# A change to a kernel

A Trainium2 kernel in raw Bass. Each change is traced through the code before it is run; then its result is given, and at the end why.

## The inputs

From the reference program:

~~~python
D_MODEL = 1024
BATCH = 1
SEQ = 256
DEPTH = 2
ATTN_HEADS = 8
HEAD_DIM = 64
ATTN_WIDTH = ATTN_HEADS * HEAD_DIM
CONV_WIDTH = D_MODEL - ATTN_WIDTH
CONV_K = 3
ROPE_DIM = HEAD_DIM // 4
ROPE_THETA = 500000.0
DILATED_PAIRS = ((128, 1), (512, 4), (2048, 16))
SSM_GROUP = 16
SSM_GROUPS = D_MODEL // SSM_GROUP
SSM_STATE = 64
D_FF = ((8 * D_MODEL // 3 + 255) // 256) * 256
N_EXPERTS = 8
TOP_K = 2
D_FF_EXPERT = 7 * D_MODEL // 2
RMS_EPS = 1e-6
N_EVEN = (DEPTH + 1) // 2
N_ODD = DEPTH // 2
EVEN_SPLITS = (ATTN_WIDTH, 2 * ATTN_WIDTH, 3 * ATTN_WIDTH,
               3 * ATTN_WIDTH + CONV_WIDTH, 3 * ATTN_WIDTH + 2 * CONV_WIDTH)
kernel_name = 'hybrid_dilated_conv_s5_moe_trunk'
~~~

The reference program's inputs, by name, type and shape:

~~~text
x: float32 [1, 256, 1024]
c: float32 [1, 1024]
positions: int32 [1, 256]
mod_w: float32 [2, 1024, 6144]
mod_b: float32 [2, 6144]
norm_mix_g: float32 [2, 1024]
norm_ffn_g: float32 [2, 1024]
ev_w_in: float32 [1, 1024, 3072]
ev_conv_w: float32 [1, 3, 512]
ev_w_out: float32 [1, 1024, 1024]
ffn_w_gate: float32 [1, 1024, 2816]
ffn_w_up: float32 [1, 1024, 2816]
ffn_w_down: float32 [1, 2816, 1024]
ssm_a_re: float32 [1, 64, 64]
ssm_a_im: float32 [1, 64, 64]
ssm_log_step: float32 [1, 64]
ssm_b_re: float32 [1, 64, 64, 16]
ssm_b_im: float32 [1, 64, 64, 16]
ssm_c_re: float32 [1, 64, 16, 64]
ssm_c_im: float32 [1, 64, 16, 64]
ssm_d: float32 [1, 1024]
glu_w: float32 [1, 1024, 2048]
glu_b: float32 [1, 2048]
moe_router_w: float32 [1, 1024, 8]
moe_router_b: float32 [1, 8]
moe_w_gate: float32 [1, 8, 1024, 3584]
moe_w_up: float32 [1, 8, 1024, 3584]
moe_w_down: float32 [1, 8, 3584, 1024]
final_norm_g: float32 [1024]
~~~

## The kernel

This version passes the check below. Parts that the changes do not touch are left out, as marked.

~~~python
from contextlib import ExitStack
import numpy as np
import concourse.bass as bass
from concourse import mybir
ALU = mybir.AluOpType
ACT = mybir.ActivationFunctionType
AX = mybir.AxisListType
F32 = mybir.dt.float32
I32 = mybir.dt.int32
P = 128
D = 1024
T = 256
NC = D // P
# ... lines 14 to 16 left out
D_FFE = 3584
EXPERTS = 8
FB = 256
FF_UNITS = D_FF // FB
ROUND = 512
ROUNDS = D_FFE // ROUND
BLK = 32
LEAST = 2
SLOT = 128
UPTO = [min(8 * (e + 1), 14 + 2 * e) if e else 8 for e in range(EXPERTS)]
MOST = UPTO[-1]
GATHERS = MOST * BLK // SLOT
GATHERED = [-(-n * BLK // SLOT) for n in UPTO]
GATHER_AT = [range(GATHERED[e - 1] if e else 0, GATHERED[e]) for e in range(EXPERTS)]
GU, DN = 2, 1
STEP = GU + DN
PAIRS = ROUNDS * EXPERTS * STEP
assert T <= 8 * BLK and MOST == 2 * T // BLK + LEAST * (EXPERTS - 2)
GROUPS, GCH, STATES = 64, 16, 64
LB = P // GCH
KB = T // LB
# ... lines 38 to 40 left out
RING = 14
PIECE = 2048
W_IN, W_OUT, SSM, GLU = 12, 4, 3 * BATCHES, 8
MORE, MORE_AT = 2, EXPERTS * STEP
# ... lines 45 to 50 left out
C_ID, C_ROT, C_ONE, C_TRI, C_BIAS, C_IOTA, C_REV, C_INV = 0, 240, 368, 496, 624, 1008, 1136, 1152
C_EPS, C_QUAD = 1153, 1154
C_THR, C_E1, C_E32, C_SID = 1155, 1161, 1169, 1185
C_SEL = 1213
C_ALL = 1341
K_C, K_MODB, K_GAIN, K_CONV, K_D, K_GLUB, K_ARE, K_AIM, K_LS, K_RB, K_RW = 0, 8, 104, 144, 156, 164, 180, 212, 244, 276, 292
# ... lines 57 to 59 left out
def two_pi_parts():
    full = 2 * np.pi
    first = 6.28125
# ... lines 63 to 66 left out
    at = {}
# ... lines 68 to 72 left out
        for kind, i, s in at[n]:
# ... lines 74 to 90 left out
def pair_plan():
    plan, last, queue = [], {}, list(range(RING // 2))
    for n in range(PAIRS):
        if n < RING // 2:
            s = n
        elif MORE_AT <= n < MORE_AT + MORE:
            s = RING // 2 + n - MORE_AT
            queue.append(s)
        else:
            s = queue.pop(0)
            queue.append(s)
        plan.append((s, last.get(s)))
# ... lines 103 to 108 stand in the diff
    return 16 * sum(parts(m) for m in range(n % RING, n + 1, RING))
# ... lines 110 to 116 stand in the diff
            return ctx.enter_context(nc.sbuf_tensor(name, [P, cols], dt))
        def sem(name):
            return ctx.enter_context(nc.semaphore(name))
# ... lines 120 to 132 stand in the diff
        modc = sb("modc", 96)
        acol = sb("acol", 4 * NC)
# ... lines 135 to 140 stand in the diff
        def resid(k):
            return A if k < 2 else B
        def scratch(k):
            return B if k < 2 else A
        ident = consts[:, C_ID:C_ID + P]
        rot = consts[:, C_ROT:C_ROT + P]
        ones = consts[:, C_ONE:C_ONE + P]
        tri = consts[:, C_TRI:C_TRI + P]
        att_bias = consts[:, C_BIAS:C_BIAS + 384]
# ... lines 150 to 155 left out
        def take(n):
            nonlocal o
            o += n
            assert o <= 10240
            return work[:, o - n:o]
# ... lines 161 to 181 left out
        xs = xz[:, 0:2048].rearrange("p (r t k) -> p r t k", r=2, k=KB)
        U4 = ust.rearrange("p (i s k) -> p i s k", i=4, k=KB)
        gT = zbuf.rearrange("p (c t) -> p c t", c=NC)
        sig = ust
        hg = arena[:, 0:MOST * 256]
        h_tm, sel, places, spread = more[:, 0:2048], more[:, 2048:3840], more[:, 3840:4736], more[:, 4736:5760]
        o = 0
# ... lines 189 to 204 stand in the diff
        def part(k, which):
            at = 48 * (k // 2) + 24 * (k % 2) + 8 * which
            return modc[:, at:at + 8]
        ssm = [ssm_par[:, i * 512:(i + 1) * 512].rearrange("p (t c) -> p t c", c=GCH) for i in range(4)]
        b_re, b_im, c_re, c_im = ssm
        cond_late = ssm_par[:, 0:NC * 32]
        cond_row = acc[:, 6144:6144 + D]
        mod_piece = arena[:, 14336:14336 + PIECE]
# ... lines 213 to 216 left out
        ring_full = [sem(f"ring_full{s}") for s in range(RING)]
        cond_moved, cond_row_loaded, cond_row_ready = sem("cond_moved"), sem("cond_row_loaded"), sem("cond_row_ready")
        mod_piece_full, mod_piece_done = sem("mod_piece_full"), sem("mod_piece_done")
        piece_done = sem("piece_done")
        (cols_loaded, x_loaded, tables_loaded, ssm_loaded, dve_step, pos_loaded,) = [sem(n) for n in "cols_loaded x_loaded tables_loaded ssm_loaded dve_step pos_loaded".split()]
        (act_step, pool_step, cond_exp, cond_ready, dt_ready,) = [sem(n) for n in "act_step pool_step cond_exp cond_ready dt_ready".split()]
        (decay_arg, mag_ready, angle_ready, sines_ready, powers_ready,) = [sem(n) for n in "decay_arg mag_ready angle_ready sines_ready powers_ready".split()]
        (reversed_ready, squares_ready, sumsq_ready, rms_ready, norm_ready, h_ready,) = [sem(n) for n in "reversed_ready squares_ready sumsq_ready rms_ready norm_ready h_ready".split()]
        (x_updated, mod_taken, proj_act, proj_dve, rope_psum,) = [sem(n) for n in "x_updated mod_taken proj_act proj_dve rope_psum".split()]
        (rope_ready, u_padded, scores_ready, masked_ready, negmax_ready,) = [sem(n) for n in "rope_ready u_padded scores_ready masked_ready negmax_ready".split()]
        (exp_ready, probs_ready, pt_psum, pt_ready, pv_ready,) = [sem(n) for n in "exp_ready probs_ready pt_psum pt_ready pv_ready".split()]
        (attn_out, conv_out, gate_act, hid_ready, bsm_ready,) = [sem(n) for n in "attn_out conv_out gate_act hid_ready bsm_ready".split()]
        (ct_ready, cz_ready, param_psum, param_evac, bt_spilled,) = [sem(n) for n in "ct_ready cz_ready param_psum param_evac bt_spilled".split()]
        (ct_spilled, kc_spilled, kc_zeroed, u_turned, u_ready, v_ready,) = [sem(n) for n in "ct_spilled kc_spilled kc_zeroed u_turned u_ready v_ready".split()]
        (xs_ready, xz_zeroed) = [sem(n) for n in "xs_ready xz_zeroed".split()]
        (y_laid, yd_ready, gelu_ready, sig_ready,) = [sem(n) for n in "y_laid yd_ready gelu_ready sig_ready".split()]
        (logits_turned, logits_taken, logits_ready, htm_psum, htm_ready, picked_ready, gap_ready,) = [sem(n) for n in "logits_turned logits_taken logits_ready htm_psum htm_ready picked_ready gap_ready".split()]
# ... lines 234 to 241 stand in the diff
        def expert_at(rnd, e):
            return (rnd * EXPERTS + e) * STEP
        def pair_slot(n):
            s = PAIR_PLAN[n][0]
            if s < RING // 2:
                return ring[:, 2 * s * PIECE:(2 * s + 2) * PIECE]
            s -= RING // 2
            return more[:, 2 * s * PIECE:(2 * s + 2) * PIECE]
        def pair_sem(n):
            s = PAIR_PLAN[n][0]
            return ring_full[2 * s] if s < RING // 2 else (more_full0, more_full1)[s - RING // 2]
        def pair_full(n):
# ... lines 254 to 259 stand in the diff
            return PS[:, 3, n * P:(n + 1) * P]
        def blocks_upto(eng, experts=range(EXPERTS)):
            return [eng.value_load(items[0:1, e:e + 1], min_val=LEAST * (e + 1), max_val=UPTO[e]) for e in experts]
        block = ctx.enter_context(nc.Block())
        @block.sync
        def _(sp):
            def load(n, src):
                if n >= RING:
                    sp.wait_ge(piece_done, n - RING + 1)
                sp.dma_start(slot(n), src).then_inc(ring_full[n % RING], 16)
            for n in range(DENSE):
                load(n, dense_in[n])
            sp.wait_ge(bt_spilled, 16 * BATCHES)
            for q in range(BATCHES):
                load(DENSE + q, ssm_scr[q])
            sp.wait_ge(kc_zeroed, 16 * BATCHES)
            sp.wait_ge(kc_spilled, 16 * BATCHES)
            for q in range(BATCHES):
                n = DENSE + BATCHES + q
                sp.wait_ge(piece_done, n - RING + 1)
                for b in range(LB):
                    lag = GCH * (LB - 1 - b)
                    sp.dma_start(slot(n)[:, 256 * b:256 * (b + 1)], kc_scr[q, lag:lag + P, :]).then_inc(ring_full[n % RING], 16)
            for q in range(BATCHES):
                if q == 0:
                    sp.wait_ge(ct_spilled, 16 * BATCHES)
# ... lines 286 to 290 left out
            def load_pair(n):
                sp.dma_start(pair_slot(n), expert_in[n]).then_inc(pair_sem(n), 16)
            for n in range(RING // 2):
                sp.wait_ge(piece_done, 1 + max(m for m in range(PRE) if m % RING in (2 * n, 2 * n + 1)))
                load_pair(n)
            sp.wait_ge(items_ready, 1)
            upto = blocks_upto(sp)
            for n in range(RING // 2, PAIRS):
                prior = PAIR_PLAN[n][1]
                if prior is None:
                    sp.wait_ge(e_gather, GATHERS)
                    sp.wait_ge(spread_psum, 1)
                else:
                    step, k = divmod(prior, STEP)
# ... lines 305 to 310 stand in the diff
        def _(pe):
            used = [0]
            def piece():
                n = used[0]
# ... lines 315 to 319 left out
            def sums(k, bank):
                for cp in range(4):
                    pe.wait_ge(squares_ready, 4 * k + cp + 1)
                    for c in (2 * cp, 2 * cp + 1):
                        mm = pe.matmul(PS[:, bank, 0:T], ones, scratch(k)[:, c, :], start=(c == 0), stop=(c == NC - 1))
                mm.then_inc(sumsq_ready, 1)
# ... lines 326 to 333 left out
            def spin(n, bank):
                for _ in range(n):
                    pe.matmul(PS[:, bank, 0:T], ident, consts[:, 0:T], start=True, stop=True)
# ... lines 337 to 395 left out
            def attend(h):
# ... lines 397 to 401 left out
                pe.matmul(PS[r0:r0 + 64, bank, 0:256], vT[:, h * 64:(h + 1) * 64], pt[:, 0:256], start=True, stop=False,
                          skip_group_check=True)
# ... lines 404 to 466 left out
            def down(f):
# ... lines 468 to 471 left out
                for j in range(2):
                    for n in range(NC):
                        mm = pe.matmul(PS[:, 4 + n // 2, (n % 2) * T:(n % 2 + 1) * T],
# ... lines 475 to 477 left out
                                       skip_group_check=True)
# ... lines 479 to 501 left out
            for gp in range(2):
                for bp in range(2):
                    for i in range(4):
                        rows = slice(32 * i, 32 * i + 32)
# ... lines 506 to 528 left out
            for q in range(BATCHES):
                w = piece().rearrange("p (b g c) -> p g b c", b=LB, g=16)
                for s in range(4):
                    for i in range(4):
                        mm = pe.matmul(own(q, s, i), U4[:, i, 4 * q + s], w[:, 4 * s + i, :], start=(s == 0), stop=False,
                                       skip_group_check=True)
                mm.then_inc(piece_done, 1)
            for q in range(BATCHES):
                w = piece().rearrange("p (t r m) -> p t r m", t=BT, r=2)
                pe.wait_ge(xs_ready, 2 * (q + 1))
                for s in range(4):
                    for ri in range(2):
                        for i in range(4):
                            tl, rows = 2 * s + i // 2, slice(64 * (i % 2), 64 * (i % 2) + 64)
# ... lines 543 to 572 left out
            M = r[5]
# ... lines 574 to 578 left out
            def gather(g):
# ... lines 580 to 588 left out
                mm.then_inc(e_gather, 1)
            def spread_turn():
                pe.wait_ge(spread_ready, 1)
                pe.wait_ge(hg_ready, 4)
                for k in range(8):
                    mm = pe.transpose(PS[:, 4 + k // 4, (k % 4) * P:(k % 4 + 1) * P], spread[:, k * P:(k + 1) * P], ident)
                mm.then_inc(spread_psum, 1)
            def gate_up(at, fresh):
                for c in range(NC):
# ... lines 598 to 600 left out
                    for q in range(4):
                        mm = pe.matmul(PS[32 * q:32 * q + 32, 0, 0:256], hbuf[:, c * BLK:(c + 1) * BLK],
                                       w[:, q * 256:(q + 1) * 256], start=(c == 0), stop=(c == NC - 1))
                mm.then_inc(gu_done, 1)
            def e_down(at):
                for ch in range(4):
                    w = pair_slot(at + GU)[:, ch * D:(ch + 1) * D]
                    for q in range(4):
# ... lines 609 to 620 stand in the diff
            gather(0)
            pe.wait_ge(items_ready, 1)
            upto = blocks_upto(pe, range(EXPERTS // 2))
# ... lines 624 to 633 stand in the diff
                        for g in GATHER_AT[e]:
                            gather(g)
                        if e == 3:
                            spread_turn()
                    if rnd == 0 and e == 0:
                        pe.wait_ge(hbuf_ready, 1)
                        gate_up(at, True)
                    else:
                        first = upto[-1] * rnd + upto[e - 1] if e else upto[-1] * rnd
                        pe.wait_ge(hbuf_ready, first + 1)
                        pe.wait_ge(e_hid, first)
                        gate_up(at, True)
# ... lines 646 to 654 stand in the diff
                        pe.wait_ge(e_hid, j + upto[-1] * rnd)
                        gate_up(at, False)
# ... lines 657 to 675 stand in the diff
            def copy(out_ap, in_ap):
                return act.activation(out_ap, in_ap, ACT.Copy)
            act.dma_start(cols[:, :], cols_in).then_inc(cols_loaded, 16)
            act.dma_start(consts[:, :], consts_in).then_inc(tables_loaded, 16)
            act.dma_start(buf_a, xt_in).then_inc(x_loaded, 16)
            act.wait_ge(cols_loaded, 16)
            act.activation(att_st[:, 0:8], cols[:, K_C:K_C + 8], ACT.Exp, scale=-1.0).then_inc(cond_exp, 1)
            act.activation(s_cols[0], cols[:, K_LS:K_LS + 32], ACT.Exp).then_inc(dt_ready, 1)
            def squares(k, wait):
                for cp in range(4):
                    wait(cp)
                    act.activation(scratch(k)[:, 2 * cp:2 * cp + 2, :], resid(k)[:, 2 * cp:2 * cp + 2, :],
                                   ACT.Square).then_inc(squares_ready, 1)
            def root(k, bank):
                act.wait_ge(sumsq_ready, k + 1)
                act.activation(stat[:, :], PS[:, bank, 0:T], ACT.Sqrt, scale=1.0 / D,
                               bias=consts[:, C_EPS:C_EPS + 1]).then_inc(rms_ready, 1)
            def shift(k, chunks=range(NC)):
                for c in chunks:
                    act.wait_ge(norm_ready, NC * k + c + 1)
                    act.activation(H[:, c, :], scratch(k)[:, c, :], ACT.Identity, bias=part(k, 0)[:, c:c + 1]).then_inc(h_ready, 1)
# ... lines 697 to 728 left out
            def exps(h):
# ... lines 730 to 734 left out
                act.activation(s[:, 128:384], s[:, 128:384], ACT.Exp, bias=nm[:, 1:2], scale=0.125,
                               accum_out=l[:, 1:2]).then_inc(exp_ready, 1)
# ... lines 737 to 751 left out
            def param_step(q, s, use):
                if s in (0, 1):
# ... lines 754 to 758 left out
                    if s == 1:
                        act.wait_ge(param_evac, use + 2)
                        act.dma_start(ssm_scr[q], bt_out).then_inc(bt_spilled, 16)
                if s == 2:
                    param_take(use, kc_turned(q), 256)
                    act.wait_ge(ct_ready, q + 1)
                    act.dma_start(ssm_scr[BATCHES + q], ct_out).then_inc(ct_spilled, 16)
                if s == 3:
                    param_take(use, kc(q), 256)
                    act.wait_ge(param_evac, use + 1)
                    act.dma_start(kc_scr[q, 0:P, :], kc(q)).then_inc(kc_spilled, 16)
            def row_piece(m):
                if m:
                    act.wait_ge(mod_piece_done, m)
                act.dma_start(mod_piece, rows_in[m]).then_inc(mod_piece_full, 16)
            for f in range(FF_UNITS):
                act.wait_ge(piece_done, AT["gate", f] + 1)
# ... lines 776 to 781 stand in the diff
                if ROW_PIECES[f] > 0:
                    row_piece(sum(ROW_PIECES[:f]))
                for n in (3 * f, 3 * f + 1, 3 * f + 2) + ((3 * FF_UNITS,) if f == FF_UNITS - 1 else ()):
                    for kind, i, s, use in PLAN.get(n, []):
# ... lines 786 to 788 left out
            squares(2, x_wait(2))
# ... lines 790 to 794 left out
            for q in range(BATCHES):
                act.wait_ge(piece_done, AT_BT + q + 1)
                for ri in range(2):
                    for g in range(2):
                        rows = slice(64 * g, 64 * g + 64)
# ... lines 800 to 805 left out
            for i in range(4):
# ... lines 807 to 809 left out
                for j in range(2):
                    at = (i % 2) * 512 + j * T
                    a = act.activation(sig[:, at:at + T], PS[:, 6 + i % 2, j * T:(j + 1) * T], ACT.Sigmoid,
                                       bias=cols[:, K_GLUB + 8 + 2 * i + j:K_GLUB + 9 + 2 * i + j])
# ... lines 814 to 823 left out
            def take_gathered(g):
                act.wait_ge(e_gather, g + 1)
                bank = 6 - 2 * (g % 2)
                copy(hg[:, g * 1024:(g + 1) * 1024].rearrange("p (j c r) -> p c j r", j=4, c=NC),
                     PS[:, bank:bank + 2, :].rearrange("p b (c j r) -> p (b c) j r", c=4, j=4)).then_inc(hg_ready, 1)
# ... lines 829 to 831 left out
            upto = blocks_upto(act)
            take_gathered(0)
            take_gathered(1)
            for e in range(EXPERTS):
                for g in GATHER_AT[e] if e else ():
                    take_gathered(g)
                if e == 3:
                    act.wait_ge(spread_psum, 1)
                    copy(reps, PS[:, 4:6, :].rearrange("p b n -> p (b n)")).then_inc(reps_ready, 1)
                if e == 0:
                    act.wait_ge(gu_done, 1)
                    silu().then_inc(silu_ready, 1)
                with act.Fori(upto[e - 1] if e else 1, upto[e]) as j:
                    act.wait_ge(gu_done, j + 1)
                    silu().then_inc(silu_ready, 1)
            for rnd in range(1, ROUNDS):
# ... lines 848 to 859 stand in the diff
            steps = [0]
            def link(ins):
                steps[0] += 1
                ins.then_inc(dve_step, 1)
                dve.wait_ge(dve_step, steps[0])
            def tt(o_, a, b, op):
                return dve.tensor_tensor(o_, a, b, op)
# ... lines 867 to 876 left out
            tt(cond32.rearrange("p (c n) -> p c n", c=NC), att_st[:, 8:16].unsqueeze(2).broadcast_to([P, NC, 32]),
               cols[:, K_C:K_C + 8].unsqueeze(2).broadcast_to([P, NC, 32]), ALU.mult).then_inc(cond_ready, 1)
# ... lines 879 to 882 left out
            def inv_rms(k):
                dve.wait_ge(rms_ready, k + 1)
                link(dve.reciprocal(stat[:, :], stat[:, :]))
# ... lines 886 to 895 left out
            def mod_take(first, last, turned):
                dve.wait_ge(piece_done, AT["mod", 2 * last + 1] + 1)
                g = first
                while g <= last:
                    upto = min(last, g // 4 * 4 + 3)
# ... lines 901 to 980 left out
            def rope(s):
# ... lines 982 to 984 left out
                rows = (qT, kT)[s // 2][:, (s % 2) * 512:(s % 2 + 1) * 512].rearrange("p (c t) -> p c t", c=2)
# ... lines 986 to 993 left out
            for w in (8, 9):
                dve.wait_ge(piece_done, AT["in", w] + 1)
                dve.wait_ge(proj_act, 7 + w - 8)
                rows = ub[:, 2 * (w - 8):2 * (w - 8) + 2, 2:T + 2]
# ... lines 998 to 1009 left out
            def scale(h):
# ... lines 1011 to 1039 left out
            def residual(k, ch, src):
                return dve.scalar_tensor_tensor(resid(k)[:, ch, :], src, part(k, 2)[:, ch:ch + 1], resid(k)[:, ch, :],
                                                ALU.mult, ALU.add)
# ... lines 1043 to 1139 left out
            for i in range(4):
                dve.wait_ge(piece_done, AT_GLU + 2 * i + 1)
                dve.wait_ge(sig_ready, i + 1)
                for j in range(2):
                    s = sig[:, (i % 2) * 512 + j * T:(i % 2) * 512 + (j + 1) * T]
                    bias = cols[:, K_GLUB + 2 * i + j:K_GLUB + 2 * i + j + 1]
# ... lines 1146 to 1154 left out
            logit, eq, first, rest, second, M, place = r
# ... lines 1156 to 1171 left out
            few, run, ahead = nbs
# ... lines 1173 to 1188 left out
            for g in range(GATHERS):
# ... lines 1190 to 1195 left out
                for t_ in range(2):
                    part_of = sel[:, t_ * MOST * BLK + g * SLOT:t_ * MOST * BLK + (g + 1) * SLOT]
                    at = places[:, g * SLOT:(g + 1) * SLOT]
                    s = dve.scalar_tensor_tensor(part_of, at, slot_of[1][:, t_:t_ + 1], part_of, ALU.is_equal, ALU.add)
                s.then_inc(sel_ready, 1)
            dve.wait_ge(pick_exp, 1)
            link(dve.tensor_scalar(r2[6], r2[5], 1.0, None, ALU.add))
            link(dve.reciprocal(r2[6], r2[6]))
            link(tt(r2[7], r2[5], r2[6], ALU.mult))
            for k, src in enumerate((slot_of[0], slot_of[1], r2[6], r2[7])):
# ... lines 1206 to 1211 stand in the diff
                return a[:, bass.ds(j * 256, 256)]
            def gate_hid():
                return tt(e_hid_b, e_act_b, PS[:, 0, SLOT:2 * SLOT], ALU.mult)
            def turn_hid():
                return dve.transpose(hidT, e_hid_b)
            def keep(dst, rnd):
                if rnd == 0:
                    return dve.tensor_copy(dst, PS[:, 1, 0:256])
                return tt(dst, dst, PS[:, 1, 0:256], ALU.add)
            def gate_rows(j):
# ... lines 1222 to 1233 stand in the diff
                    dve.wait_ge(hidT_ready, blocks * rnd)
                gate_hid().then_inc(e_hid, 1)
                if rnd:
                    dve.wait_ge(down_done, blocks * rnd)
                    keep(wide_block(acc, blocks - 1), rnd - 1).then_inc(acc_done, 1)
                else:
# ... lines 1240 to 1278 stand in the diff
            def link(ins):
                steps[0] += 1
                ins.then_inc(pool_step, 1)
                pool.wait_ge(pool_step, steps[0])
            def tt(o_, a, b, op):
                return pool.tensor_tensor(o_, a, b, op)
# ... lines 1285 to 1292 left out
            pool.wait_ge(h_ready, 2 * NC)
# ... lines 1294 to 1297 left out
            for q in range(BATCHES):
# ... lines 1299 to 1301 left out
                for g in range(2):
                    rows = slice(64 * g, 64 * g + 64)
# ... lines 1304 to 1320 left out
            pool.wait_ge(h_ready, 3 * NC)
# ... lines 1322 to 1328 left out
            def load_block(j):
                return pool.tensor_copy(hbuf, hg[:, bass.ds(j * 256, 256)])
            pool.wait_ge(items_ready, 1)
            upto = blocks_upto(pool)
            pool.wait_ge(hg_ready, 1)
            pool.tensor_copy(hbuf, hg[:, 0:256]).then_inc(hbuf_ready, 1)
            for e in range(EXPERTS):
                pool.wait_ge(hg_ready, GATHERED[e])
# ... lines 1337 to 1350 stand in the diff
    rope = HEAD // 4
    for m in range(P):
        d = m % HEAD
        if d < rope // 2:
            t[m + rope // 2, C_ROT + m] = -1.0
        elif d < rope:
            t[m - rope // 2, C_ROT + m] = 1.0
        if d < rope:
            t[m, C_INV] = np.float32(500000.0) ** np.float32(-2.0 * (d % (rope // 2)) / rope)
    t[:, C_ONE:C_ONE + P] = 1.0
    t[:, C_TRI:C_TRI + P] = np.triu(np.ones((P, P)), 1)
    dist = np.arange(T)[:, None] - np.arange(T)[None, :]
    many = sum(((dist >= 0) & (dist <= w) & (dist % dil == 0)).astype(int) for w, dil in ((128, 1), (512, 4), (2048, 16)))
    bias = np.where(many > 0, 8.0 * np.log(np.maximum(many, 1)), -1e30)
    t[:, C_BIAS:C_BIAS + 128] = bias[:128, :128]
    t[:, C_BIAS + 128:C_BIAS + 384] = bias[128:, :]
    t[:, C_IOTA:C_IOTA + P] = np.arange(P)
    t[:, C_REV:C_REV + 16] = np.tile(8 - np.arange(8), 2)
    t[:, C_EPS] = EPS
    for a in range(2):
        for b in range(2):
            for r in range(P):
                if r // 16 % 2 == a:
                    t[r, C_SEL + 32 * (2 * a + b) + 16 * b + r % 16] = 1.0
    t[::32, C_QUAD] = 1.0
    t[:, C_THR:C_THR + 6] = BLK * np.arange(LEAST, 8)
    t[:, C_E1:C_E1 + 8] = LEAST * (1 + np.arange(8))
    t[:, C_E32:C_E32 + 16] = np.tile(LEAST * BLK * np.arange(8), 2)
    t[:, C_SID:C_SID + MOST] = BLK * np.arange(MOST)[None, :] + np.arange(P)[:, None] % BLK
    return t
def kernel(x, c, positions, mod_w, mod_b, norm_mix_g, norm_ffn_g, ev_w_in, ev_conv_w, ev_w_out, ffn_w_gate, ffn_w_up,
# ... lines 1382 to 1387 left out
    def rows_in(w):
# ... lines 1389 to 1409 left out
    first = np.stack([quarters(w_g), quarters(w_u)], axis=5).reshape(ROUNDS, EXPERTS, P, GU, 2 * PIECE).transpose(0, 1, 3, 2, 4)
    last = w_d.reshape(EXPERTS, ROUNDS, 4, 4, BLK, D).transpose(1, 0, 2, 4, 3, 5)
    last = last.reshape(ROUNDS, EXPERTS, P, DN, 2 * PIECE).transpose(0, 1, 3, 2, 4)
    expert_stream = np.concatenate([first, last], axis=2).reshape(-1, P, 2 * PIECE)
    mix_g, ffn_g = np.asarray(norm_mix_g), np.asarray(norm_ffn_g)
    small = np.concatenate([
        columns(c), columns(mod_b), columns(mix_g[0]), columns(ffn_g[0]), columns(mix_g[1]), columns(ffn_g[1]),
        columns(final_norm_g), columns(np.asarray(ev_conv_w)[0]), columns(ssm_d), columns(glu_b),
        states(np.asarray(ssm_a_re)[0]), states(np.asarray(ssm_a_im)[0]),
        states(np.repeat(np.asarray(ssm_log_step)[0][:, None], STATES, 1)),
        np.broadcast_to(np.tile(np.asarray(moe_router_b)[0], 2), (P, 16)),
        np.asarray(moe_router_w)[0].reshape(NC, P, EXPERTS).transpose(1, 0, 2).reshape(P, -1)], axis=1)
    ssm_small = np.concatenate([states(np.asarray(ssm_b_re)[0]), states(np.asarray(ssm_b_im)[0]),
                                states(np.asarray(ssm_c_re)[0].transpose(0, 2, 1)),
# ... lines 1424 to 1430 stand in the diff
    arrays = {"in_" + n: np.ascontiguousarray(a) for n, a in arrays.items()}
    nc = bacc.Bacc("TRN2", target_bir_lowering=False, num_devices=1, dynamic_dma_scratch_size=1024)
# ... lines 1433 to 1439 stand in the diff
~~~

## The check

Each version is built for the chip and then run in the instruction-level simulator with its race detector on. The run must end, and the outputs must be finite and agree with the reference within bounds. A version can fail by a data race, a semaphore race, a deadlock, NaN or inf, wrong values, a read of memory that it has not written, or a refusal by the build. The simulator fills memory that was never written with NaN and refuses most reads of bytes that still belong to an earlier tile. The race detector takes semaphore waits and drains, with what follows from them, as order. Queue order serves between TensorE's matmuls and transposes, except in the row-tile case below; on another engine it does not order a compute instruction's write after an earlier compute instruction's read, whatever the distance. It also counts as data races, when nothing orders them, two engines on one PSUM bank and 32-partition quadrant, reads included; two matmuls from different row tiles of one tiling mode into one bank and quadrant; and two Pool instructions in which different Q7 cores both read or both write the same 16 partitions, the cores being counted from each operand's start partition. A wait on an engine's compute instruction covers its earlier compute instructions. Most reads of SBUF or PSUM bytes last written under another tensor's name are refused, padding included.

## Change 1, to the kernel above

~~~diff
--- before.py
+++ after.py
@@ -103,6 +103,10 @@
         last[s] = n
     return plan
 PAIR_PLAN = pair_plan()
+Y_PAIR, W_PAIR = sorted({s: n for n, (s, _) in enumerate(PAIR_PLAN)}.values())[:2]
+LAST_E = EXPERTS - 1
+FREE_AT = Y_PAIR // STEP % EXPERTS
+assert Y_PAIR % STEP == 0 and W_PAIR == Y_PAIR + 1 and FREE_AT < LAST_E
 def parts(n):
     return LB if DENSE + BATCHES <= n < DENSE + 2 * BATCHES else 1
 def landed(n):
@@ -110,7 +114,7 @@
 ORDER = stream_order()
 AT = {key: n for n, key in enumerate(ORDER)}
 assert len(ORDER) == DENSE
-def trunk_kernel(nc, xt_in, pos_in, cols_in, consts_in, ssm_in, c_in, rows_in, dense_in, expert_in, ssm_scr, kc_scr, out):
+def trunk_kernel(nc, xt_in, pos_in, cols_in, gain_in, consts_in, ssm_in, c_in, rows_in, dense_in, expert_in, ssm_scr, kc_scr, y_scr, out):
     ctx = ExitStack()
     with ctx:
         def sb(name, cols, dt=F32):
@@ -120,13 +124,13 @@
         PS = ctx.enter_context(nc.psum_tensor("PS", [P, 8, 512], F32))
         ring = sb("ring", RING * PIECE)
         buf_b = sb("buf_b", NC * T)
-        arena = sb("arena", MOST * 256 + MORE * 2 * PIECE + 1612 + MOST * 256)
+        arena = sb("arena", MOST * 256 + MORE * 2 * PIECE + 1624 + MOST * 256)
         buf_a = arena[:, 0:2048]
         buf_h = arena[:, 2048:4096]
         work = arena[:, 4096:14336]
         more = arena[:, MOST * 256:MOST * 256 + MORE * 2 * PIECE]
-        extra = arena[:, MOST * 256 + MORE * 2 * PIECE:MOST * 256 + MORE * 2 * PIECE + 1612]
-        acc = arena[:, MOST * 256 + MORE * 2 * PIECE + 1612:]
+        extra = arena[:, MOST * 256 + MORE * 2 * PIECE:MOST * 256 + MORE * 2 * PIECE + 1624]
+        acc = arena[:, MOST * 256 + MORE * 2 * PIECE + 1624:]
         ssm_par, bb, pows, phasor = acc[:, 0:2048], acc[:, 2048:3072], acc[:, 3072:4096], acc[:, 4096:6144]
         consts = sb("consts", C_ALL)
         cols = sb("cols", K_ALL)
@@ -135,6 +139,7 @@
         stat = sb("stat", T)
         items = sb("items", EXPERTS, I32)
         m8 = sb("m8", TILES)
+        slots_i = sb("slots_i", 4, I32)
         def chunked(b):
             return b.rearrange("p (c t) -> p c t", c=NC)
         A, B, H = chunked(buf_a), chunked(buf_b[:, :]), chunked(buf_h)
@@ -189,16 +194,18 @@
         def take(n):
             nonlocal o
             o += n
-            assert o <= 1612
+            assert o <= 1624
             return extra[:, o - n:o]
         hbuf, hidT, reps = take(256), take(SLOT), take(1024)
         e_act_b, e_hid_b = stat[:, 0:SLOT], stat[:, SLOT:2 * SLOT]
-        gtmp, accb, gtb = consts[:, 0:256], consts[:, 496:752], consts[:, 752:1008]
+        gtmp, gf_quads, accb, gtb = [consts[:, 256 * n:256 * (n + 1)] for n in range(4)]
+        gf_cols = accb
         logit_t = reps[:, 256:512]
         r = [take(16) for _ in range(7)]
         r2 = [take(2) for _ in range(8)]
         over, nbs = take(48), [take(8) for _ in range(3)]
         slot_of = [take(2) for _ in range(2)]
+        weight_of, row_sum, row_rms, held = [take(2) for _ in range(2)], take(2), take(2), take(1)
         mod_bT = cols[:, K_MODB:K_MODB + 96]
         def gain(k):
             return cols[:, K_GAIN + 8 * k:K_GAIN + 8 * k + 8]
@@ -234,8 +241,11 @@
         (pick_exp, pos_ready, items_ready, places_ready, sel_ready,) = [sem(n) for n in "pick_exp pos_ready items_ready places_ready sel_ready".split()]
         (e_gather, hg_ready, spread_ready, spread_psum, reps_ready, more_full0, more_full1) = [sem(n) for n in "e_gather hg_ready spread_ready spread_psum reps_ready more_full0 more_full1".split()]
         (hbuf_ready, gu_done, silu_ready, e_hid, hidT_ready,) = [sem(n) for n in "hbuf_ready gu_done silu_ready e_hid hidT_ready".split()]
-        (down_done, acc_done, part_zeroed, gate_part, gt_ready,) = [sem(n) for n in "down_done acc_done part_zeroed gate_part gt_ready".split()]
-        (e_scat, e_x, final_ready,) = [sem(n) for n in "e_scat e_x final_ready".split()]
+        (down_done, acc_done, gate_part, gt_ready, gf_laid, gf_psum, gf_ready) = [sem(n) for n in "down_done acc_done gate_part gt_ready gf_laid gf_psum gf_ready".split()]
+        (y_scaled, y_stored, y_filled, y_all, y_part, slots_ready, weights_ready, gain_loaded) = [sem(n) for n in "y_scaled y_stored y_filled y_all y_part slots_ready weights_ready gain_loaded".split()]
+        (mixed_ready, sum_ready, root_ready) = [sem(n) for n in "mixed_ready sum_ready root_ready".split()]
+        y_back = [sem(f"y_back{n}") for n in range(4)]
+        (e_scat, final_ready,) = [sem(n) for n in "e_scat final_ready".split()]
         (out_stored,) = [sem(n) for n in "out_stored".split()]
         def slot(n):
             return ring[:, (n % RING) * PIECE:(n % RING + 1) * PIECE]
@@ -254,6 +264,8 @@
             s = PAIR_PLAN[n][0]
             dense_uses = sum(parts(m) for m in range(PRE) if m % RING == 2 * s) if s < RING // 2 else 0
             return pair_sem(n), 16 * (dense_uses + sum(PAIR_PLAN[m][0] == s for m in range(n + 1)))
+        y_rows = [pair_slot(Y_PAIR)[:, n * D:(n + 1) * D] for n in range(4)]
+        gain_row, rows_sq, out_rows = pair_slot(W_PAIR)[:, 0:D], pair_slot(W_PAIR)[:, D:2 * D], pair_slot(W_PAIR)[:, 2 * D:4 * D]
         def mod_cell(g):
             return PS[:, 6 + g // 4 % 2, g % 4 * P:(g % 4 + 1) * P]
         def gap_cell(n):
@@ -305,6 +317,13 @@
                     rnd, e = divmod(step, EXPERTS)
                     sp.wait_ge(gu_done if k < GU else down_done, upto[e] + upto[-1] * rnd)
                 load_pair(n)
+            sp.wait_ge(y_filled, 16 * -(-MOST * BLK // T))
+            with sp.Fori(0, upto[LAST_E - 1] - 1) as j:
+                sp.wait_ge(y_scaled, j + 1)
+                sp.dma_start(y_scr[bass.ds(j * BLK, BLK), :].rearrange("i (q n) -> q i n", q=4),
+                             acc[:, bass.ds(j * 256, 256)]).then_inc(y_stored, 16)
+            sp.wait_ge(gu_done, upto[FREE_AT] + upto[-1] * (ROUNDS - 1))
+            sp.dma_start(gain_row, gain_in.partition_broadcast(P).rearrange("p o d -> p (o d)")).then_inc(gain_loaded, 16)
         AT_BT, AT_T, AT_CT = DENSE, DENSE + BATCHES, DENSE + 2 * BATCHES
         AT_GLU = DENSE + SSM
         @block.tensor
@@ -609,12 +628,27 @@
                         mm = pe.matmul(PS[32 * q:32 * q + 32, 1, 0:256], hidT[:, ch * BLK:(ch + 1) * BLK],
                                        w[:, q * 256:(q + 1) * 256], start=(ch == 0), stop=(ch == 3))
                 mm.then_inc(down_done, 1)
-            def scatter(first=False, last=False):
-                for h in range(2):
+            def gate_row():
+                pe.wait_ge(gf_laid, 1)
+                for c in range(NC):
+                    mm = pe.matmul(PS[32 * (c // 2):32 * (c // 2) + 32, 2, c % 2 * P:(c % 2 + 1) * P], gf_cols[:, 32 * c:32 * c + 32], ident,
+                                   start=(c % 2 == 0), stop=True, skip_group_check=True)
+                mm.then_inc(gf_psum, 1)
+            def turn_resid():
+                pe.wait_ge(hg_ready, GATHERS)
+                pe.wait_ge(reps_ready, 1)
+                for t_ in range(2):
+                    for c in range(NC):
+                        at = t_ * T + c % 2 * P
+                        mm = pe.matmul(PS[:, 4 + c // 2, at:at + P], B[:, c, t_ * P:(t_ + 1) * P], ident,
+                                       start=(t_ == 0 and c % 2 == 0), stop=False, skip_group_check=True)
+                mm.then_inc(e_scat, 1)
+            def scatter(last=False):
+                for t_ in range(2):
                     for q in range(4):
                         rows = slice(BLK * q, BLK * q + BLK)
-                        mm = pe.matmul(PS[:, 4 + q, h * T:(h + 1) * T], accb[rows, h * P:(h + 1) * P], gtb[rows, :],
-                                       start=(first and h == 0), stop=last, skip_group_check=True)
+                        mm = pe.matmul(PS[:, 4 + q, t_ * T:(t_ + 1) * T], gtb[rows, t_ * P:(t_ + 1) * P], accb[rows, :],
+                                       start=False, stop=last, skip_group_check=True)
                 mm.then_inc(e_scat, 1)
             spin(3, 3)
             pe.wait_ge(htm_ready, 4)
@@ -624,10 +658,10 @@
             gather(1)
             upto += blocks_upto(pe, range(EXPERTS // 2, EXPERTS))
             for rnd in range(ROUNDS):
-                if rnd == ROUNDS - 1:
-                    pe.wait_ge(part_zeroed, 1)
-                    pe.wait_ge(reps_ready, 1)
-                    scatter(first=True)
+                if rnd == 1:
+                    gate_row()
+                if rnd == ROUNDS - 2:
+                    turn_resid()
                 for e in range(EXPERTS):
                     at = expert_at(rnd, e)
                     if rnd == 0 and e:
@@ -646,9 +680,6 @@
                         pe.wait_ge(hidT_ready, first)
                         pe.wait_ge(acc_done, first)
                         e_down(at - STEP)
-                        if e and rnd == ROUNDS - 1:
-                            pe.wait_ge(gt_ready, upto[e - 1])
-                            scatter()
                     pe.wait_ge(*pair_full(at + GU))
                     with pe.Fori(upto[e - 1] + 1 if e else 1, upto[e]) as j:
                         pe.wait_ge(hbuf_ready, j + upto[-1] * rnd + 1)
@@ -657,19 +688,19 @@
                         pe.wait_ge(hidT_ready, j + upto[-1] * rnd)
                         pe.wait_ge(acc_done, j + upto[-1] * rnd)
                         e_down(at)
-                        if rnd == ROUNDS - 1:
-                            pe.wait_ge(gt_ready, j)
+                        if rnd == ROUNDS - 1 and e == LAST_E:
+                            pe.wait_ge(y_scaled, j - 1)
+                            pe.wait_ge(gt_ready, j - upto[e - 1] + 1)
                             scatter()
             pe.wait_ge(hidT_ready, upto[-1] * ROUNDS)
             pe.wait_ge(acc_done, upto[-1] * ROUNDS)
             e_down(expert_at(ROUNDS - 1, EXPERTS - 1))
-            pe.wait_ge(gt_ready, upto[-1])
+            pe.wait_ge(y_scaled, upto[-1] - 1)
+            pe.wait_ge(gt_ready, upto[-1] - upto[LAST_E - 1] + 1)
             scatter()
-            pe.wait_ge(gt_ready, upto[-1] + 1)
-            pe.wait_ge(acc_done, upto[-1] * ROUNDS + 1)
+            pe.wait_ge(y_scaled, upto[-1])
+            pe.wait_ge(gt_ready, upto[-1] - upto[LAST_E - 1] + 2)
             scatter(last=True)
-            spin(3, 2)
-            sums(4, 0)
         @block.scalar
         def _(act):
             steps = [0]
@@ -776,6 +807,10 @@
                 if f:
                     act.wait_ge(hid_ready, f)
                 act.activation(f_act, PS[:, 0, :], ACT.Silu).then_inc(gate_act, 1)
+                if f == 4:
+                    for n in range(-(-MOST * BLK // T)):
+                        rows = min(T, MOST * BLK - n * T)
+                        act.dma_start(y_scr[n * T:n * T + rows, :], xt_in.rearrange("p (h d) -> (p h) d", d=D)[0:rows, :]).then_inc(y_filled, 16)
                 if f == 0:
                     act.wait_ge(cond_row_loaded, 16)
                     act.activation(cond_row, cond_row, ACT.Silu).then_inc(cond_row_ready, 1)
@@ -848,12 +883,21 @@
                 with act.Fori(0, upto[-1]) as j:
                     act.wait_ge(gu_done, j + upto[-1] * rnd + 1)
                     silu().then_inc(silu_ready, 1)
-            squares(4, lambda cp: act.wait_ge(e_x, cp + 1))
-            root(4, 0)
-            for cp in range(4):
-                at = slice(2 * cp * T, 2 * (cp + 1) * T)
-                act.wait_ge(final_ready, 2 * (cp + 1))
-                act.dma_start(out[:, at], buf_h[:, at]).then_inc(out_stored, 16)
+            act.activation(held, consts[:, C_EPS:C_EPS + 1], ACT.Sqrt)
+            act.wait_ge(weights_ready, 1)
+            for t_ in range(2):
+                act.wait_ge(y_back[t_], 16)
+                act.activation(y_rows[2 * t_], y_rows[2 * t_], ACT.Copy, scale=weight_of[0][:, t_:t_ + 1]).then_inc(y_part, 1)
+            for t_ in range(2):
+                act.wait_ge(mixed_ready, t_ + 1)
+                act.activation(rows_sq, y_rows[2 * t_], ACT.Square, accum_out=row_sum[:, t_:t_ + 1]).then_inc(sum_ready, 1)
+                act.wait_ge(sum_ready, t_ + 1)
+                act.activation(row_rms[:, t_:t_ + 1], row_sum[:, t_:t_ + 1], ACT.Sqrt, scale=1.0 / D,
+                               bias=consts[:, C_EPS:C_EPS + 1]).then_inc(root_ready, 1)
+            for n in range(4):
+                at = slice(n * 512, (n + 1) * 512)
+                act.wait_ge(final_ready, n + 1)
+                act.dma_start(out[:, at], out_rows[:, at]).then_inc(out_stored, 16)
             act.wait_ge(out_stored, 16 * 4)
         @block.vector
         def _(dve):
@@ -1206,6 +1250,16 @@
                 for t_ in range(2):
                     s = dve.tensor_scalar(spread[:, (2 * k + t_) * P:(2 * k + t_ + 1) * P], ones, src[:, t_:t_ + 1], None, ALU.mult)
             s.then_inc(spread_ready, 1)
+            for k in range(2):
+                s = dve.tensor_copy(slots_i[:, 2 * k:2 * k + 2], slot_of[k])
+            s.then_inc(slots_ready, 1)
+            link(tt(r2[0][:, 0:1], run[:, LAST_E - 1:LAST_E], consts[:, C_E1 + LAST_E - 1:C_E1 + LAST_E], ALU.add))
+            link(dve.tensor_scalar(r2[0][:, 0:1], r2[0][:, 0:1], float(BLK), -float(BLK), ALU.mult, ALU.add))
+            for k in range(2):
+                s = dve.scalar_tensor_tensor(weight_of[k], slot_of[k], r2[0][:, 0:1], r2[6 + k], ALU.is_lt, ALU.mult)
+            s.then_inc(weights_ready, 1)
+            dve.wait_ge(mod_taken, 5)
+            dve.tensor_copy(gf_cols.rearrange("p (c n) -> p c n", c=NC), part(3, 2).unsqueeze(2).broadcast_to([P, NC, 32])).then_inc(gf_laid, 1)
             def col(a, at):
                 return a[:, bass.ds(at, 1)]
             def wide_block(a, j):
@@ -1222,12 +1276,22 @@
                 sid = col(consts, j + C_SID)
                 dve.scalar_tensor_tensor(gtb, reps[:, 0:256], sid, reps[:, 512:768], ALU.is_equal, ALU.mult)
                 dve.scalar_tensor_tensor(gtmp, reps[:, 256:512], sid, reps[:, 768:1024], ALU.is_equal, ALU.mult).then_inc(gate_part, 1)
-                dve.wait_ge(gate_part, j + 1)
+                dve.wait_ge(gate_part, j - upto_6 + 2)
                 tt(gtb, gtb, gtmp, ALU.add).then_inc(gt_ready, 1)
+            def scale_block(j):
+                dve.wait_ge(acc_done, blocks * (ROUNDS - 1) + j + 2)
+                tt(wide_block(acc, j), wide_block(acc, j), gf_quads, ALU.mult).then_inc(y_scaled, 1)
             def keep_last(j):
                 tt(accb, wide_block(acc, j), PS[:, 1, 0:256], ALU.add).then_inc(acc_done, 1)
+                dve.wait_ge(acc_done, blocks * (ROUNDS - 1) + j + 2)
+                tt(accb, accb, gf_quads, ALU.mult).then_inc(y_scaled, 1)
+            def block_step(j, rnd):
+                dve.wait_ge(silu_ready, j + blocks * rnd + 1)
+                dve.wait_ge(hidT_ready, j + blocks * rnd)
+                gate_hid().then_inc(e_hid, 1)
+                dve.wait_ge(down_done, j + blocks * rnd)
             dve.wait_ge(items_ready, 1)
-            blocks = dve.value_load(items[0:1, EXPERTS - 1:EXPERTS], min_val=LEAST * EXPERTS, max_val=MOST)
+            upto_6, blocks = blocks_upto(dve, (LAST_E - 1, LAST_E))
             for rnd in range(ROUNDS):
                 dve.wait_ge(silu_ready, blocks * rnd + 1 if rnd else 1)
                 if rnd:
@@ -1240,39 +1304,57 @@
                     dve.nop().then_inc(acc_done, 1)
                 dve.wait_ge(e_hid, blocks * rnd + 1 if rnd else 1)
                 turn_hid().then_inc(hidT_ready, 1)
-                if rnd == ROUNDS - 1:
-                    dve.wait_ge(reps_ready, 1)
-                    dve.wait_ge(part_zeroed, 1)
-                    dve.nop().then_inc(gt_ready, 1)
-                with dve.Fori(1, blocks) as j:
-                    dve.wait_ge(silu_ready, j + blocks * rnd + 1)
-                    dve.wait_ge(hidT_ready, j + blocks * rnd)
-                    gate_hid().then_inc(e_hid, 1)
-                    dve.wait_ge(down_done, j + blocks * rnd)
-                    if rnd < ROUNDS - 1:
+                if rnd == 1:
+                    dve.wait_ge(gf_psum, 1)
+                    dve.tensor_copy(gf_quads, PS[:, 2, 0:256]).then_inc(gf_ready, 1)
+                if rnd < ROUNDS - 1:
+                    with dve.Fori(1, blocks) as j:
+                        block_step(j, rnd)
                         keep(wide_block(acc, j - 1), rnd).then_inc(acc_done, 1)
-                    dve.wait_ge(e_hid, j + blocks * rnd + 1)
-                    turn_hid().then_inc(hidT_ready, 1)
-                    if rnd == ROUNDS - 1:
-                        dve.wait_ge(e_scat, j + 1)
-                        keep_last(j - 1)
-                        dve.wait_ge(gt_ready, j)
-                        gate_rows(j - 1)
+                        dve.wait_ge(e_hid, j + blocks * rnd + 1)
+                        turn_hid().then_inc(hidT_ready, 1)
+            rnd = ROUNDS - 1
+            dve.wait_ge(gf_ready, 1)
+            dve.wait_ge(reps_ready, 1)
+            dve.wait_ge(e_scat, 1)
+            dve.nop().then_inc(gt_ready, 1)
+            with dve.Fori(1, upto_6) as j:
+                block_step(j, rnd)
+                keep(wide_block(acc, j - 1), rnd).then_inc(acc_done, 1)
+                dve.wait_ge(e_hid, j + blocks * rnd + 1)
+                turn_hid().then_inc(hidT_ready, 1)
+                scale_block(j - 1)
+            with dve.Fori(upto_6, blocks) as j:
+                block_step(j, rnd)
+                dve.wait_ge(e_hid, j + blocks * rnd + 1)
+                turn_hid().then_inc(hidT_ready, 1)
+                dve.wait_ge(e_scat, j - upto_6 + 1)
+                keep_last(j - 1)
+                dve.wait_ge(gt_ready, j - upto_6 + 1)
+                gate_rows(j - 1)
+            dve.wait_ge(e_scat, blocks - upto_6 + 1)
+            dve.wait_ge(gt_ready, blocks - upto_6 + 1)
+            gate_rows(blocks - 1)
+            for t_ in range(2):
+                dve.wait_ge(y_part, t_ + 1)
+                dve.wait_ge(y_back[2 + t_], 16)
+                link(dve.scalar_tensor_tensor(y_rows[2 * t_ + 1], y_rows[2 * t_ + 1], weight_of[1][:, t_:t_ + 1], y_rows[2 * t_],
+                                              ALU.mult, ALU.add))
             dve.wait_ge(down_done, blocks * ROUNDS)
-            dve.wait_ge(e_scat, blocks + 1)
             keep_last(blocks - 1)
-            dve.wait_ge(gt_ready, blocks)
-            gate_rows(blocks - 1)
-            dve.wait_ge(e_scat, blocks + 2)
-            dve.wait_ge(mod_taken, 5)
-            for q in range(4):
+            dve.wait_ge(e_scat, blocks - upto_6 + 2)
+            for t_ in range(2):
+                tt(y_rows[2 * t_].rearrange("p (q n) -> p q n", q=4), PS[:, 4:8, t_ * T:(t_ + 1) * T],
+                   y_rows[2 * t_ + 1].rearrange("p (q n) -> p q n", q=4), ALU.add).then_inc(mixed_ready, 1)
+            dve.wait_ge(gain_loaded, 16)
+            for t_ in range(2):
+                dve.wait_ge(mixed_ready, t_ + 1)
+                dve.wait_ge(root_ready, t_ + 1)
+                link(dve.reciprocal(row_rms[:, t_:t_ + 1], row_rms[:, t_:t_ + 1]))
                 for h in range(2):
-                    s = residual(3, 2 * q + h, PS[:, 4 + q, h * T:(h + 1) * T])
-                s.then_inc(e_x, 1)
-            inv_rms(4)
-            for c in range(NC):
-                dve.scalar_tensor_tensor(H[:, c, :], B[:, c, :], gain(4)[:, c:c + 1], stat[:, :], ALU.mult,
-                                         ALU.mult).then_inc(final_ready, 1)
+                    at = slice(h * 512, (h + 1) * 512)
+                    dve.scalar_tensor_tensor(out_rows[:, t_ * D + h * 512:t_ * D + (h + 1) * 512], y_rows[2 * t_][:, at],
+                                             row_rms[:, t_:t_ + 1], gain_row[:, at], ALU.mult, ALU.mult).then_inc(final_ready, 1)
         @block.gpsimd
         def _(pool):
             steps = [0]
@@ -1337,14 +1419,19 @@
                 with pool.Fori(upto[e - 1] if e else 1, upto[e]) as j:
                     pool.wait_ge(gu_done, j)
                     load_block(j).then_inc(hbuf_ready, 1)
-            pool.wait_ge(e_gather, GATHERS)
-            pool.wait_ge(spread_psum, 1)
-            pool.memset(accb, 0.0)
-            pool.memset(gtb, 0.0).then_inc(part_zeroed, 1)
             for rnd in range(1, ROUNDS):
                 with pool.Fori(0, upto[-1]) as j:
                     pool.wait_ge(gu_done, j + upto[-1] * rnd)
                     load_block(j).then_inc(hbuf_ready, 1)
+            pool.wait_ge(y_stored, upto[LAST_E - 1] * 16 - 16)
+            pool.sem_inc(y_all, 1)
+            pool.wait_ge(y_all, 1)
+            pool.wait_ge(slots_ready, 1)
+            for k in range(2):
+                for t_ in range(2):
+                    pool.indirect_dma_start(out=y_rows[2 * t_ + k], out_offset=None, in_=y_scr[:, :],
+                                            in_offset=bass.IndirectOffsetOnAxis(ap=slots_i[:, 2 * k + t_:2 * k + t_ + 1], axis=0)
+                                            ).then_inc(y_back[2 * k + t_], 16)
 def shape_constants():
     t = np.zeros((P, C_ALL), np.float32)
     t[:, C_ID:C_ID + P] = np.eye(P)
@@ -1424,7 +1511,7 @@
                                 states(np.asarray(ssm_c_im)[0].transpose(0, 2, 1))], axis=1)
     arrays = {
         "xt": np.asarray(x)[0].T.reshape(NC, P, T).transpose(1, 0, 2).reshape(P, -1),
-        "positions": np.asarray(positions), "small": small, "consts": shape_constants(), "ssm_small": ssm_small,
+        "positions": np.asarray(positions), "small": small, "final_gain": np.asarray(final_norm_g).reshape(1, D), "consts": shape_constants(), "ssm_small": ssm_small,
         "c_row": np.asarray(c).reshape(1, D), "mod_rows": mod_cols,
         "dense_stream": dense_stream, "expert_stream": expert_stream,
     }
@@ -1433,7 +1520,8 @@
     args = [nc.dram_tensor(n, a.shape, mybir.dt.from_np(a.dtype), kind="ExternalInput").ap() for n, a in arrays.items()]
     ssm_scr = nc.dram_tensor("ssm_scratch", (2 * BATCHES, P, PIECE), F32, kind="Internal").ap()
     kc_scr = nc.dram_tensor("kc_scratch", (BATCHES, P + GCH * (LB - 1), 2 * P), F32, kind="Internal").ap()
-    out = nc.dram_tensor("out_t", (P, NC * T), F32, kind="ExternalOutput").ap()
-    trunk_kernel(nc, *args, ssm_scr, kc_scr, out)
+    y_scr = nc.dram_tensor("y_scratch", (MOST * BLK, D), F32, kind="Internal").ap()
+    out = nc.dram_tensor("out_t", (P, 2 * D), F32, kind="ExternalOutput").ap()
+    trunk_kernel(nc, *args, ssm_scr, kc_scr, y_scr, out)
     res = run_bass_kernel_spmd(nc, [arrays], core_ids=[0]).results[0]["out_t"]
-    return np.asarray(res).reshape(P, NC, LB, KB).transpose(3, 2, 1, 0).reshape(1, T, D)
+    return np.asarray(res).reshape(P, 2, D).transpose(1, 0, 2).reshape(LB, KB, D).transpose(1, 0, 2).reshape(1, T, D)
~~~

### Trace

1. The hunks in order.
- `Y_PAIR, W_PAIR, LAST_E, FREE_AT`: the two expert slots freed first.
- Signature: `gain_in`, `y_scr`.
- `arena` grows by 12 columns and `slots_i` is added.
- `gtmp, gf_quads, accb, gtb` are now four 256-column pieces of `consts`; `weight_of`, `row_sum`, `row_rms`, `held` are new.
- Semaphores: `part_zeroed` and `e_x` go; `gf_*`, `y_*`, `slots_ready`, `weights_ready`, `gain_loaded`, `mixed/sum/root_ready` come.
- `y_rows`, `gain_row`, `rows_sq`, `out_rows` lie in pair slots.
- SP: block stores and the gain load.
- PE: `gate_row` (bank 2), `turn_resid` (banks 4-7), transposed `scatter`.
- ACT: DRAM fill, weighted rows, row norm, output.
- DVE: slots, weights, a split last round, final rows.
- Pool: memsets removed, four indirect gathers.
- Host: new tensors and output layout.

2. Space. MOST=28, so `arena` has 7168+8192+1624+7168 = 24152 columns, 96608 bytes. `ring` 114688, `buf_b` 8192, `consts` 5364, `modc` 384, `acol` 128, `stat` 1024, `items` 32, `slots_i` 16. `cols` ends after K_RW=292 plus 64 router columns, about 1424. The sum is 227860 plus the small `m8`. 224 KiB less the requested 1024 bytes of scratch is about 228,200, leaving about 300 bytes. `TILES` is not printed, but a few tiles fit. `extra` takes 1612 + 4+2+2+1 = 1621, within 1624.

3. Slots. PAIRS=168. Before n=24 slots rotate by seven; at 24 and 25 slots 7 and 8 enter, after which the order from n=26 is 3,4,5,6,0,1,2,7,8. The last uses are 159..167. `Y_PAIR`=159 is slot 7 and `W_PAIR`=160 is slot 8, both in `more`. 159//3=53, 53%8=5, so `FREE_AT`=5 and the assertions hold. Both are gate/up pairs, last read by `gate_up` of expert 5. The gain load waits `gu_done, upto[FREE_AT] + upto[-1] * (ROUNDS - 1)`, which covers those reads.
Could the gathers overwrite `Y_PAIR` early? They follow `y_stored`, hence `y_scaled` of block upto_6-2, hence its `down_done`. Expert 6 has at least two blocks, so that block belongs to expert 6 and its down product follows expert 5's gate/up on PE. Closed.

4. Constants overwritten.
- `gf_cols` (512:768) covers `tri` and the attention bias; DVE writes it after `spread_ready`, past positions and attention. The lines that read `tri` are left out, but the slots spread there already depend on positions.
- `gf_quads` (256:512) covers `ones`. DVE's spread reads reach PE through `spread_ready`, and PE's `gate_row` at round 1 raises `gf_psum`, awaited before the copy.
- `gtmp` covers `ident`. Its last printed reader is `turn_resid`; DVE waits `e_scat` 1. The removed `spin(3, 2)` and `sums(4, 0)` would have read it and `ones`.
- `gtb` (768:1024) clips 16 columns of iota, used before the gathers.
- C_EPS=1153, C_E1 and C_SID stay intact.

5. `gate_row`. For c=0..7 the output is quadrant c//2, columns (c%2)*128. `start` on even c clears that bank and quadrant; odd c finds clear bits and overwrites, as the Trainium skill's PSUM page states. The value is the gate of channel 256q+n, matching the quad layout of `acc`. DVE waits `mod_taken` 5: can it hang? No `mod_take` stands after this point in the old code, where the same wait came later, so all five precede it.

6. `turn_resid` at round 5. `hg_ready` 7 and `reps_ready` 1 show that ACT has emptied banks 4-7. c=0,t=0 starts bank 4; c=1 and both t=1 parts land on clear columns. Later `scatter` adds with K=32 and M=128: row tile q writes only bank 4+q, so two row tiles never share a bank. Its output is token by channel, the same shape as the residual.

7. Last round counts, with U=upto_6 and N=blocks. The preface leaves `acc_done` 6N+1. At j=1 `keep` makes 6N+2 and `scale_block(0)` waits 6N+0+2. Middle trip j: the scale waits 6N+j+1, just made. At j=U-1 `y_scaled` is U-1.
Second loop, j=U: `down_done` U+6N covers block U-1; `e_scat` 1 and `gt_ready` 1 hold; `keep_last(U-1)` makes `y_scaled` U. `gate_part` waits U-1-U+2=1. `gt_ready` becomes 2.
PE at j=U+1 issues down for block U, waits `y_scaled` U and `gt_ready` 2, scatters block U-1, and makes `e_scat` 2. DVE at j=U+1 waits exactly that before touching `accb` again.
Last: DVE j=N-1 needs `e_scat` N-U; PE's loop has made 1+(N-1-U). After it PE waits `y_scaled` N-1 and `gt_ready` N-U+1, both present, and scatters. DVE then runs `gate_rows(N-1)`, and after `keep_last(N-1)` PE's waits N and N-U+2 hold. With N=U+2 the loop has one trip and still balances.

8. Does the gathered work placed before `keep_last(blocks - 1)` create a cycle? It waits `y_part` from ACT, which waits `y_back`. Pool needs `gu_done` up to 7N-1 and `y_stored`. PE issues its last gate/up and down without needing that keep. Before it ACT has its silu work, the `held` activation and the `weights_ready` wait, which DVE meets ahead of its rounds. No cycle.

9. DRAM. MOST*BLK=896 gives fills of 256,256,256,128 rows, four increments of 16; SP waits 64. Stores are blocks 0..U-2, U-1 in number, at most 25; Pool waits 16(U-1), the full total, so a mixture of partial completions cannot satisfy it. Unstored rows hold finite fill and get weight zero through `is_lt` against 32(run+14)-32. The definition of `run` is left out; with C_E1[6]=14 as its added least count, it gives U. Blocks U-1 onwards go through PE, so no slot is counted twice.
The store pairs [128,256] with `q i n` = [4,32,256]: equal counts, p=32q+i. Dim 0 carries partitions on the SBUF side. The Trainium skill does not say whether a builder minds the different split.

10. Indices. `slots_i` column 2k+t feeds `y_rows[2t+k]` and `y_back[2k+t]`. ACT uses `y_back[t]` with `y_rows[2t]` and weight 0; DVE uses `y_back[2+t]` with `y_rows[2t+1]` and weight 1. `weight_of[1]` reaches DVE through `weights_ready`, ACT, `y_part`. `link` orders the later overwrite of `y_rows[2t]`. The add has one PSUM input, which is legal for VectorE.

11. Row norm. `rows_sq` sits apart from gain and output; its second write follows `sum_ready` 1. `row_rms` passes by `root_ready`, the reciprocal is linked, and gain waits `gain_loaded`. Output piece n is t*1024+h*512, ordered by `final_ready` n+1. The host maps t*128+p to (LB, KB) and swaps, the old token order. `held` is never read. `ACT.Copy` with a [P,1] scale: the Trainium skill allows pointer scales on ACTIVATE, but a builder restriction on Copy is not shown.

12. Weighing. No ordering or count fault emerged. The riskiest new access is the gather into `y_rows`, closed by `pool.wait_ge(y_stored, upto[LAST_E - 1] * 16 - 16)` and the chain behind it. Residual doubt lies in the unseen `run` and in builder acceptance of the reshaped store. The forecast is a pass.

Verdict before the run: it passes the check (chance of passing: 77 in 100).

### Result

The version was refused by the build.

~~~text
negative_wait: it waits on a semaphore against a negative constant, or a register that may be negative, for which a chip waits for ever: leave such a wait out: ['DVE_tmp_12096', 'DVE_tmp_12127', 'DVE_tmp_12135', 'DVE_tmp_12149', 'DVE_tmp_12171', 'PE_tmp_10174', 'PE_tmp_10207', 'PE_tmp_10212', 'PE_tmp_10224', 'Pool_tmp_12623']
loaded_wait: it waits on a semaphore against a value that is loaded from memory and that nothing bounds; a chip waits for ever on a negative one: load it with value_load(min_val=, max_val=), which asserts them, or wait against max(value, 0): ['DVE_tmp_12096', 'DVE_tmp_12127', 'DVE_tmp_12135', 'DVE_tmp_12149', 'DVE_tmp_12171', 'PE_tmp_10174', 'PE_tmp_10212', 'PE_tmp_10224']
~~~

## Trying a fix

The build rejects waits whose register value it cannot prove non-negative. Change 1 subtracts loaded values: DVE forms `j - upto_6` or `blocks - upto_6` for `gate_part`, `e_scat` and `gt_ready`; PE likely owns 10174, 10212 and 10224 through its three `gt_ready` differences. Names absent from `loaded_wait` are likely PE_tmp_10207, `upto[-1] - 1`, and Pool_tmp_12623, `upto[LAST_E - 1] * 16 - 16`. The true values are positive, as 14 <= U < N, so the arithmetic can become sums. U-1 DVE increments in the first last-round loop turn the counts into `j` and `blocks`. PE's `y_scaled` N-1 wait is redundant: `gt_ready` N comes from `gate_rows(N-2)`, after the scaling in `keep_last(N-2)`. Counting the gain load on `y_stored` makes Pool's total 16U; `y_back` then orders it before DVE's reads.

~~~diff
--- before.py
+++ after.py
@@ -324,5 +324,5 @@
                              acc[:, bass.ds(j * 256, 256)]).then_inc(y_stored, 16)
             sp.wait_ge(gu_done, upto[FREE_AT] + upto[-1] * (ROUNDS - 1))
-            sp.dma_start(gain_row, gain_in.partition_broadcast(P).rearrange("p o d -> p (o d)")).then_inc(gain_loaded, 16)
+            sp.dma_start(gain_row, gain_in.partition_broadcast(P).rearrange("p o d -> p (o d)")).then_inc(y_stored, 16)
         AT_BT, AT_T, AT_CT = DENSE, DENSE + BATCHES, DENSE + 2 * BATCHES
         AT_GLU = DENSE + SSM
@@ -691,14 +691,13 @@
                         if rnd == ROUNDS - 1 and e == LAST_E:
                             pe.wait_ge(y_scaled, j - 1)
-                            pe.wait_ge(gt_ready, j - upto[e - 1] + 1)
+                            pe.wait_ge(gt_ready, j)
                             scatter()
             pe.wait_ge(hidT_ready, upto[-1] * ROUNDS)
             pe.wait_ge(acc_done, upto[-1] * ROUNDS)
             e_down(expert_at(ROUNDS - 1, EXPERTS - 1))
-            pe.wait_ge(y_scaled, upto[-1] - 1)
-            pe.wait_ge(gt_ready, upto[-1] - upto[LAST_E - 1] + 1)
+            pe.wait_ge(gt_ready, upto[-1])
             scatter()
             pe.wait_ge(y_scaled, upto[-1])
-            pe.wait_ge(gt_ready, upto[-1] - upto[LAST_E - 1] + 2)
+            pe.wait_ge(gt_ready, upto[-1] + 1)
             scatter(last=True)
         @block.scalar
@@ -1277,5 +1276,5 @@
                 dve.scalar_tensor_tensor(gtb, reps[:, 0:256], sid, reps[:, 512:768], ALU.is_equal, ALU.mult)
                 dve.scalar_tensor_tensor(gtmp, reps[:, 256:512], sid, reps[:, 768:1024], ALU.is_equal, ALU.mult).then_inc(gate_part, 1)
-                dve.wait_ge(gate_part, j - upto_6 + 2)
+                dve.wait_ge(gate_part, j + 1)
                 tt(gtb, gtb, gtmp, ALU.add).then_inc(gt_ready, 1)
             def scale_block(j):
@@ -1325,14 +1324,16 @@
                 turn_hid().then_inc(hidT_ready, 1)
                 scale_block(j - 1)
+                for counted in (gate_part, gt_ready, e_scat):
+                    dve.nop().then_inc(counted, 1)
             with dve.Fori(upto_6, blocks) as j:
                 block_step(j, rnd)
                 dve.wait_ge(e_hid, j + blocks * rnd + 1)
                 turn_hid().then_inc(hidT_ready, 1)
-                dve.wait_ge(e_scat, j - upto_6 + 1)
+                dve.wait_ge(e_scat, j)
                 keep_last(j - 1)
-                dve.wait_ge(gt_ready, j - upto_6 + 1)
+                dve.wait_ge(gt_ready, j)
                 gate_rows(j - 1)
-            dve.wait_ge(e_scat, blocks - upto_6 + 1)
-            dve.wait_ge(gt_ready, blocks - upto_6 + 1)
+            dve.wait_ge(e_scat, blocks)
+            dve.wait_ge(gt_ready, blocks)
             gate_rows(blocks - 1)
             for t_ in range(2):
@@ -1343,9 +1344,8 @@
             dve.wait_ge(down_done, blocks * ROUNDS)
             keep_last(blocks - 1)
-            dve.wait_ge(e_scat, blocks - upto_6 + 2)
+            dve.wait_ge(e_scat, blocks + 1)
             for t_ in range(2):
                 tt(y_rows[2 * t_].rearrange("p (q n) -> p q n", q=4), PS[:, 4:8, t_ * T:(t_ + 1) * T],
                    y_rows[2 * t_ + 1].rearrange("p (q n) -> p q n", q=4), ALU.add).then_inc(mixed_ready, 1)
-            dve.wait_ge(gain_loaded, 16)
             for t_ in range(2):
                 dve.wait_ge(mixed_ready, t_ + 1)
@@ -1424,5 +1424,5 @@
                     pool.wait_ge(gu_done, j + upto[-1] * rnd)
                     load_block(j).then_inc(hbuf_ready, 1)
-            pool.wait_ge(y_stored, upto[LAST_E - 1] * 16 - 16)
+            pool.wait_ge(y_stored, upto[LAST_E - 1] * 16)
             pool.sem_inc(y_all, 1)
             pool.wait_ge(y_all, 1)
~~~

The flagged differences are gone. Before the second DVE loop `gate_part` is U-1 and `gt_ready` and `e_scat` are U; the first scatter needs `gt_ready` U+1, so its increment follows DVE's own on `e_scat`. The last counts are N+1. Pool's 16U equals U-1 stores plus the gain load. The risks are `e_scat` having two incrementing engines, the indirect order of the gain read, and a runtime fault that the build refusal hid. Chance of passing: 71 in 100.

The patched version passed the check.

The run confirms that the build accepts sum-only targets and that the extra increments balance, DVE's on `e_scat` included; the patched version was not run on a chip. The last count N+1 is that of `gt_ready` and `e_scat`; `gate_part` ends at N. It cures the fault for the check. Pool's gathers now also wait for the gain load, which the change left independent. `pe.wait_ge(y_scaled, j - 1)` kept its subtraction and passed. Neither the dropped `y_scaled` wait nor the `y_stored` change was tested alone.

## Why change 1 failed

The rule is the build's own: a wait target must be provably non-negative from what bounds its register. Each load carries only its own range, 14 to 26 and 16 to 28, so the separate ranges allow 16 - 26 + 1 = -9, although the real counts have N ≥ U + 2. The declared bounds of the two single-load targets give at least 15 and 208, so the check apparently does not carry them through a subtraction. Before the change, the printed waits on loaded counts added and multiplied, and subtracted only the 1 that `gate_rows` adds back. By the real counts the old targets were never negative.

On a chip. The build refuses this version, so no program exists and nothing reaches a chip.

The trace in hindsight. Step 7 stopped short, and step 9 beside it; step 12 then forecast a pass with builder doubt only about the reshaped store. Step 7 worked the targets with real trips and N = U + 2, found them balanced, and never asked what the build can prove about `blocks - upto_6 + 1` from two separately bounded loads. Step 9 took `upto[LAST_E - 1] * 16 - 16` as the correct total and went no further; step 12 even named that wait as the line that closes the riskiest access.

The printed code held the warning. `blocks_upto` gives every load its own `min_val` and `max_val`, with nothing tying one to another. Putting opposite ends of the two ranges together shows the difference below zero at once.

The counting in step 7 holds, and the patched version keeps the order it found, one `y_scaled` wait now following from `gt_ready`. The doubts in steps 9 and 11 about the reshaped store and the Copy scale did not come true: both lines stand unchanged in the patched version.

To carry over. When a change makes a semaphore target by subtracting from or between loaded counts, test it from the declared ranges of each load as well as from the real values; here the build apparently refused even targets whose bounds keep them positive, and counting from a shared base avoided the subtraction.
